# A change to a kernel

A Trainium2 kernel in raw Bass. Each change is traced through the code before it is run; then its result is given, and at the end why.

## The inputs

From the reference program:

~~~python
D_MODEL = 1024
BATCH = 1
SEQ = 256
DEPTH = 2
HEAD_DIM = 64
ROPE_THETA = 10000.0
Q_BLOCK = 128
LN_EPS = 1e-5
A_HEADS = 4
A_KV_RANK = 128
A_IDX_HEADS = 4
A_IDX_DIM = 64
A_TOPK_MAX = 256
B_HEADS = 4
B_BLOCK = 256
B_TOPK_BLOCKS = 3
C_HEADS = 8
C_KV_HEADS = 2
C_WINDOW = 128
N_BRANCH = 3
A_W = A_HEADS * HEAD_DIM
B_W = B_HEADS * HEAD_DIM
C_W = C_HEADS * HEAD_DIM
MIX_W = A_W + B_W + C_W
IN_SIZES = (A_W, A_KV_RANK, A_IDX_HEADS * A_IDX_DIM, A_IDX_DIM, A_IDX_HEADS,
            B_W, B_W, B_W,
            C_W, C_KV_HEADS * HEAD_DIM, C_KV_HEADS * HEAD_DIM,
            N_BRANCH * D_MODEL)
N_IN = sum(IN_SIZES)
N_EXPERTS = 16
N_GROUPS = 4
EXPERTS_PER_GROUP = N_EXPERTS // N_GROUPS
TOP_K = 2
D_EXPERT = 512
DN_ALPHA = (2 * DEPTH) ** 0.25
DN_BETA = (8 * DEPTH) ** -0.25
CHUNK = 64
N_BRANCHES = 3
BRANCH_WIDTH = 512
SB_HEADS = 8
SB_HEAD_DIM = BRANCH_WIDTH // SB_HEADS
CONV_CHANNELS = BRANCH_WIDTH
CONV_WIDTH = 31
GLA_HEADS = 4
GLA_GATE_RANK = 16
def setup_inputs(seed=0):
    out = dict(first_inputs(seed))
    for name, value in second_inputs(seed + 1).items():
        if name != "x":
            out[name + "_2"] = value
    return out
def setup_inputs(seed=0):
    import zlib
    import numpy as np
    out = dict(_drawn_inputs(seed))
    spreads = {}
    factors = {'c_sinks': 4.986, 'conv_ln_b_2': 4.765, 'gla_b_alpha_2': 8.0}
    for name, (base, spread) in spreads.items():
        noise = np.random.default_rng([zlib.crc32(name.encode()), seed]).standard_normal(out[name].shape)
        drawn = base * np.exp(spread * noise) if base else spread * noise
        out[name] = __import__('jax').numpy.asarray(drawn.astype(out[name].dtype))
    for name, factor in factors.items():
        out[name] = (out[name] * factor).astype(out[name].dtype)
    return out
~~~

## The kernel

This version passes the check below. Parts that the changes do not touch are left out, as marked.

~~~python
from contextlib import ExitStack
import concourse.bass as bass
from concourse import mybir
F32 = mybir.dt.float32
F32R = mybir.dt.float32r
I32 = mybir.dt.int32
ALU = mybir.AluOpType
ACT = mybir.ActivationFunctionType
AX = mybir.AxisListType
P = 128
DM = 1024
TT = 2
DEPTH = 2
DH = 64
# ... lines 15 to 49 left out
XT_LAYER2 = 22
XT_ALL2 = 17
class At:
    def __init__(self, const, *terms):
        self.const, self.terms = const, terms
    def __add__(self, k):
        return At(self.const + k, *self.terms)
    def value(self, scale=1, more=0):
        v = self.const * scale + more
        for reg, step in self.terms:
            v = reg * (step * scale) + v
        return v
    def turn(self, n):
        assert all(step % n == 0 for _, step in self.terms), (self.terms, n)
        return At(self.const // n, *[(reg, step // n) for reg, step in self.terms])
    def slot(self, n):
        return self.const % n
# ... lines 67 to 91 left out
    for i, (grp, tt) in enumerate(groups):
# ... lines 93 to 127 left out
def plan_mixer2():
    t, g, s, steps, fills, done = 4, 2, 0, [], {("proj", 0): 0}, 0
# ... lines 130 to 137 left out
        k, (what, i, half) = next(units)
# ... lines 139 to 243 left out
    earlier = np.where(k < q, 0.0, NEG)
# ... lines 245 to 268 left out
def build(nc, d, const_at, stacks=2):
    d_const, out = d["shape_constants"], d["out_0_dram"]
    n_const = d_const.shape[1]
    with ExitStack() as ctx:
        def sb(name, shape, dt=F32, scope=ctx):
            return scope.enter_context(nc.sbuf_tensor(name, shape, dt))
        def sem(name):
            return ctx.enter_context(nc.semaphore(name))
        g_bank = [ctx.enter_context(nc.psum_tensor(f"g_bank{i}", [P, 512], F32)) for i in range(4)]
# ... lines 278 to 286 left out
        gains = sb("gains", [P, 2, DM])
        stats = sb("stats", [P, TT, 12])
        mean_var = sb("mean_var", [P, TT, 2])
        rstd = sb("rstd", [P, TT])
# ... lines 291 to 394 left out
        lin_qt = gains[:, 0, :].rearrange("p (v h n) -> p v h n", v=2, h=2)
# ... lines 396 to 401 left out
        const_in, x_in, small_in, gains_in, router_in, x_out = (
            sem(n) for n in ("const_in", "x_in", "small_in", "gains_in", "router_in", "x_out"))
        landed = [sem(f"landed{i}") for i in range(2 * RING)]
        fences = {e: sem(f"fence_{i}") for i, e in enumerate(
            (nc.sync.engine, nc.scalar.engine, nc.vector.engine, nc.tensor.engine, nc.gpsimd.engine))}
        credits = sem("credits")
        hi_ready, lo_ready, w_used = sem("hi_ready"), sem("lo_ready"), sem("w_used")
        g_free = [sem(f"g_free{i}") for i in range(4)]
        t_ready, s_ready, s_free = sem("t_ready"), sem("s_ready"), sem("s_free")
        t_free = [sem(f"t_free{i}") for i in range(2)]
        xt_hi_ready, xt_ready, x_ready = sem("xt_hi_ready"), sem("xt_ready"), sem("x_ready")
        qkv_ready, lat_t_ready, kv_lat_ready, rot_ready, rot_t_ready = (
            sem(n) for n in ("qkv_ready", "lat_t_ready", "kv_lat_ready", "rot_ready", "rot_t_ready"))
        kv_lat_done, returned = sem("kv_lat_done"), sem("returned")
        relu_ready, chosen_ready, max_ready, probs_ready, probs_t_ready, attn_ready = (
            sem(n) for n in ("relu_ready", "chosen_ready", "max_ready", "probs_ready", "probs_t_ready", "attn_ready"))
        gate_ready, merged_ready, var_ready, rstd_ready, out_ready, row_out = (
            sem(n) for n in ("gate_ready", "merged_ready", "var_ready", "rstd_ready", "out_ready", "row_out"))
        router_split, aff_ready, in_grp_ready, rounds_ready, onehot_ready, onehot_t_ready, comb_slot_ready = (
            sem(n) for n in ("router_split", "aff_ready", "in_grp_ready", "rounds_ready", "onehot_ready",
                             "onehot_t_ready", "comb_slot_ready"))
        xg_hi_ready, xg_ready, silu_ready, hid_ready, hid_hi_ready, hid_t_ready, y_hi_ready, y_ready = (
            sem(n) for n in ("xg_hi_ready", "xg_ready", "silu_ready", "hid_ready", "hid_hi_ready", "hid_t_ready",
                             "y_hi_ready", "y_ready"))
        (square_ready, normed_ready, up_silu_ready, ffn_hid_ready, ffn_hi_ready, ffn_t_ready, proj_ready, conv_u_ready,
         conv_in_ready, taps_ready, qk_t_ready, logit_ready, soft_ready, log_w_ready, stick_ready, probs_t2_ready,
         branch_ready, conv_y_ready, conv_mid_ready, lr_t_ready, alpha_in_ready, alpha_soft_ready, log_alpha_ready,
         gla_q_ready, decay_ready, k_dec_ready, state_ready, merged2_ready, gate2_ready, pad_ready, mixer_in, alpha_in) = (
            sem(n) for n in (
                "square_ready", "normed_ready", "up_silu_ready", "ffn_hid_ready", "ffn_hi_ready", "ffn_t_ready",
                "proj_ready", "conv_u_ready", "conv_in_ready", "taps_ready", "qk_t_ready", "logit_ready", "soft_ready",
                "log_w_ready", "stick_ready", "probs_t2_ready", "branch_ready", "conv_y_ready", "conv_mid_ready",
                "lr_t_ready", "alpha_in_ready", "alpha_soft_ready", "log_alpha_ready", "gla_q_ready", "decay_ready",
                "k_dec_ready", "state_ready", "merged2_ready", "gate2_ready", "pad_ready", "mixer_in", "alpha_in"))
        conv_ready, decay_k_ready, gla_sq_ready, gla_scaled, gla_r_ready = (
            sem(n) for n in ("conv_ready", "decay_k_ready", "gla_sq_ready", "gla_scaled", "gla_r_ready"))
        wo_ready, first_onehot_ready, const_rest_in, x_tile_in = (
            sem(n) for n in ("wo_ready", "first_onehot_ready", "const_rest_in", "x_tile_in"))
        pre_in, post_in, gla_ready, row_ready = sem("pre_in"), sem("post_in"), sem("gla_ready"), sem("row_ready")
        router_t_ready, comb_ready = sem("router_t_ready"), sem("comb_ready")
        def half_slot(u, h):
            return (2 * u.const + h) % (2 * RING)
        def half_of(ring, u, h):
            hs = half_slot(u, h)
            return ring[:, hs // 2, (hs % 2) * HALF:(hs % 2 + 1) * HALF]
        def unit_is_used(eng, u):
            eng.wait_ge(w_used, u.value(2, 2 * RING + 2))
        def half_is_split(u, h):
            nc.tensor.wait_ge(lo_ready, u.value(2, 2 * RING + 1 + h))
        def split_hi(u, h):
            place = u + h // 2
# ... lines 453 to 455 left out
        def split_lo(u, h):
            nc.vector.wait_ge(hi_ready, u.value(2, 1 + h))
            nc.vector.tensor_tensor(half_of(w_lo, u, h), half_of(w_raw, u, h), half_of(w_hi, u, h).bitcast(F32),
                                    ALU.subtract).then_inc(lo_ready, 1)
        def ahead_of(split):
            def ahead(u, k=0):
                split(u, 2 * k + AHEAD)
                split(u, 2 * k + AHEAD + 1)
            return ahead
        def mm3(dst, a_hi, a_lo, b_hi, b_lo, first, last):
            nc.tensor.matmul(dst, a_hi, b_hi, start=first, stop=False)
            nc.tensor.matmul(dst, a_hi, b_lo, start=False, stop=False)
            return nc.tensor.matmul(dst, a_lo, b_hi, start=False, stop=last)
        def g_wait(f):
            nc.tensor.wait_ge(g_free[f.slot(4)], f.turn(4).value(1, 1))
            return g_bank[f.slot(4)]
# ... lines 472 to 474 left out
        def pe_block(u, f, n=512, halves=(0, 1), between=None):
            for half in halves:
                uu = u + half
                s = uu.slot(RING)
                for h in range(2):
                    half_is_split(uu, h)
                    for tt in range(TT):
                        bank = g_bank[(f + tt).slot(4)] if half or h else g_wait(f + tt)
# ... lines 483 to 490 left out
        def xt_batches(tts, quads):
            return [(tt, kq) for tt in tts for kq in quads]
        def act_xt(t, quads, batches=None):
            for i, (tt, kq) in enumerate(batches or xt_batches(range(TT), range(quads))):
                nc.scalar.wait_ge(t_ready, (t + i).value(1, 1))
                nc.scalar.activation(xt_hi[:, 4 * kq:4 * kq + 4, tt * P:(tt + 1) * P],
                                     t_bank[(t + i).slot(2)][:, :].rearrange("p (a b) -> p a b", a=4),
                                     ACT.Copy).then_inc(xt_hi_ready, 1)
        def dve_xt(t, n, quads, batches=None, each=False, signal=True):
            for i, (tt, kq) in enumerate(batches or xt_batches(range(TT), range(quads))):
                nc.vector.wait_ge(xt_hi_ready, (n + i).value(1, 1))
                nc.vector.tensor_tensor(xt_lo[:, 4 * kq:4 * kq + 4, tt * P:(tt + 1) * P],
                                        t_bank[(t + i).slot(2)][:, :].rearrange("p (a b) -> p a b", a=4),
                                        xt_hi[:, 4 * kq:4 * kq + 4, tt * P:(tt + 1) * P].bitcast(F32),
                                        ALU.subtract).then_inc(t_free[(t + i).slot(2)], 1)
                if each:
                    nc.vector.drain().then_inc(xt_ready, 1)
            if signal and not each:
                nc.vector.drain().then_inc(xt_ready, 1)
# ... lines 510 to 515 left out
        def norm_first(src, dst, tt, gain, gains_at, times=1):
# ... lines 517 to 522 left out
            dve.reciprocal(rstd[:, tt:tt + 1], mean_var[:, tt, 1:2]).then_inc(var_ready, 1)
            dve.wait_ge(gains_in, gains_at)
            for kq in range(2):
                cols = slice(kq * 512, (kq + 1) * 512)
# ... lines 527 to 529 left out
        def norm_second(dst, tt, norm, bias, halves=range(2)):
            dve = nc.vector
            dve.drain()
            dve.wait_ge(rstd_ready, norm.value(1, 1))
            for kq in halves:
                cols = slice(kq * 512, (kq + 1) * 512)
                dve.scalar_tensor_tensor(out=dst[:, tt, cols], in0=dst[:, tt, cols], scalar=rstd[:, tt:tt + 1], in1=bias[:, cols],
                                         op0=ALU.mult, op1=ALU.add).then_inc(row_ready, 1)
        def act_root(norm):
            nc.scalar.activation(root_of[:, :], c("ones", 0, 1), ACT.Sqrt)
            nc.scalar.wait_ge(var_ready, norm.value(1, 1))
            nc.scalar.activation(rstd[:, :], rstd[:, :], ACT.Sqrt).then_inc(rstd_ready, 1)
        def tile_root(tt, norm):
# ... lines 543 to 545 left out
            nc.scalar.activation(rstd[:, tt:tt + 1], rstd[:, tt:tt + 1], ACT.Sqrt).then_inc(rstd_ready, 1)
# ... lines 547 to 566 left out
        def fence(eng):
            eng.sem_inc(fences[eng.engine], 1)
# ... lines 569 to 613 left out
        def _(sp):
            sp.dma_start(const[:, 0:P], d_const[:, 0:P]).then_inc(const_in, 16)
            sp.dma_start(x[:, 0, :], d["x"][:, 0:P, :].rearrange("a p n -> p (a n)")).then_inc(x_in, 16)
            def load(u, src, n=512, k=4):
                s = u.slot(RING)
                dst = w_raw[:, s, :].rearrange("p (k n) -> p k n", k=k)[:, :, 0:n]
                for h in range(2):
# ... lines 621 to 624 left out
                    sp.dma_start(dst[:, a:a + k // 2, :], src[:, a:a + k // 2, :]).then_inc(landed[hs], 16)
# ... lines 626 to 630 left out
            with sp.Fori(0, DEPTH) as l:
# ... lines 632 to 647 left out
                def round_of_experts(rnd):
                    at_r = in_round(l, rnd)
                    def expert(u, what, ex):
                        src = d[f"moe_w_{what}"].rearrange("l e k n -> (l e) k n")
# ... lines 652 to 669 left out
            if stacks == 2:
                done = sp.snap(rho, min_val=0, max_val=4)
                with sp.Fori(0, DEPTH) as l:
                    first, mixer, second = layer2(l, done)
                    def gate_up(u, w, j):
                        for h in range(4):
                            sp.wait_ge(lo_ready, u.value(2, 1 + h))
                            fence(sp)
                            for i, name in enumerate(("gate", "up")):
                                src = d[f"{w}_w_{name}_2"][bass.ds(l, 1), h * 256:(h + 1) * 256, bass.ds(j * 256, 256)]
                                sp.dma_start(half_of(w_raw, u, h).rearrange("p (k n) -> p k n", k=2)[:, :, i * 256:(i + 1) * 256],
                                             src.rearrange("a (k p) n -> p (a k) n", p=P)).then_inc(landed[half_slot(u, h)], 16)
                    def down(u, w, j):
                        src = d[f"{w}_w_down_2"][bass.ds(l, 1), bass.ds(j * 256, 256), :]
# ... lines 684 to 700 left out
                    for blk in range(2):
                        for j, br in enumerate(BRANCH2_ORDER):
                            src = d["w_branch_2"][bass.ds(l, 1), br, :, blk * 512:(blk + 1) * 512]
# ... lines 704 to 712 left out
            for tt in range(TT):
                for nb in range(2):
                    cols = slice(nb * 512, (nb + 1) * 512)
                    if stacks == 2:
                        sp.wait_ge(row_out, 2 * tt + nb + 1)
                    else:
                        sp.wait_ge(x_ready, 2 * DEPTH + 1)
                    sp.dma_start(out[:, tt * P:(tt + 1) * P, cols].rearrange("a p n -> p (a n)"), x[:, tt, cols]).then_inc(x_out, 16)
            sp.wait_ge(x_out, 32 * TT)
        @block.gpsimd
        def _(pool):
# ... lines 724 to 730 left out
            for l in range(DEPTH):
                pool.wait_ge(x_ready, 2 * l + 1)
                fence(pool)
                for i, w in enumerate(("ln1_g", "ln1_b")):
                    pool.dma_start(gains[:, i, :], d[w][bass.ds(l, 1), :].to_broadcast([P, DM])).then_inc(gains_in, 16)
# ... lines 736 to 738 left out
                pool.wait_ge(x_ready, 2 * l + 2)
                fence(pool)
                for i, w in enumerate(("ln2_g", "ln2_b")):
                    pool.dma_start(gains[:, i, :], d[w][bass.ds(l, 1), :].to_broadcast([P, DM])).then_inc(gains_in, 16)
                if stacks == 2 and l == DEPTH - 1:
                    pool.dma_start(first_gain[:, :], d["norm_pre_2"][0:1, 0, :].to_broadcast([P, DM])).then_inc(pre_in, 16)
            if stacks == 2:
                for l in range(DEPTH):
                    for i in range(3):
                        if l or i:
                            pool.wait_ge(normed_ready, 12 * l + (4 * i + 1))
                            fence(pool)
                            pool.dma_start(gains[:, 0, :], d["norm_pre_2"][bass.ds(l, 1), i, :].to_broadcast([P, DM])).then_inc(pre_in, 16)
                        pool.wait_ge(x_ready, 3 * l + (2 * DEPTH + 1 + i))
                        fence(pool)
                        if i == 1:
# ... lines 755 to 770 left out
                            for k in range(TAPS):
                                src = conv_in[:, 3, k:k + TT * P]
# ... lines 773 to 793 left out
                        pool.dma_start(gains[:, 1, :], d["norm_post_2"][bass.ds(l, 1), i, :].to_broadcast([P, DM])).then_inc(post_in, 16)
        @block.scalar
        def _(act):
            act.wait_ge(credits, 3)
            ahead = ahead_of(split_hi)
            def experts(at_r, rnd):
                def run(part, g):
                    count, held = plus(At(0, (rnd, 16)), 0, g, 4), []
                    for what, e, half, place in walk(part, at_r, g):
                        if last_down(part, what, e):
                            held.append(place)
                        elif half is not None:
                            ahead(place)
                            if what == "gate" and half == 1:
# ... lines 808 to 810 left out
                                act.activation(silu_g[:, e % 2, :], g_bank[b][:, :], ACT.Silu).then_inc(g_free[b], 1)
# ... lines 812 to 841 left out
            for l in range(DEPTH):
# ... lines 843 to 852 left out
                for blk in range(5):
# ... lines 854 to 861 left out
                    for tt in range(TT):
                        b = (f + (2 * blk + tt)).slot(4)
                        act.activation(qkv[:, tt, blk * 512:blk * 512 + n], g_bank[b][:, 0:n], ACT.Copy).then_inc(g_free[b], 1)
# ... lines 865 to 873 left out
                    if blk == 4:
                        act.wait_ge(kv_lat_done, l + 1)
                        for tt in range(TT):
                            b = (f + (10 + tt)).slot(4)
                            act.activation(kv_lat[:, tt, :], g_bank[b][:, 0:P], ACT.Copy).then_inc(g_free[b], 1)
                        act.drain().then_inc(kv_lat_ready, 1)
                for st in PLAN1:
# ... lines 881 to 890 left out
                    elif kind == "gate":
# ... lines 892 to 894 left out
                        if half:
                            unit_is_used(act, u + k)
                            for tt in range(TT):
                                b = (f + (12 + 2 * n + tt)).slot(4)
                                act.activation(gate[:, tt, n * 512:(n + 1) * 512], g_bank[b][:, :], ACT.Tanh, scale=0.5).then_inc(g_free[b], 1)
# ... lines 900 to 951 left out
                for tt in range(TT):
                    tile_root(tt, At(2 + tt, (l, 4)))
                    if l < DEPTH - 1:
# ... lines 955 to 960 left out
            for l in range(DEPTH):
                first, mixer, second = layer2(l, done)
                def in_root(i, n, junk):
                    act.wait_ge(x_ready, 3 * l + (2 * DEPTH + 1 + i))
# ... lines 965 to 967 left out
                    act.sem_inc(square_ready, 1)
                    act.wait_ge(var_ready, At(8 + n, (l, 11)).value(1, 1))
                    act.activation(rstd_in[:, :], rstd_in[:, :], ACT.Sqrt)
                    act.drain().then_inc(rstd_ready, 1)
                    act.activation(rstd_half[:, :], rstd_in[:, :], ACT.Copy, scale=0.5)
                    act.drain()
                def hand_over(i, n, u_last, fills, junk, factor, t_next, split):
                    act.activation(root_of[:, :], c("ones", 0, 1), ACT.Sqrt)
                    for tt in range(TT):
                        if tt == 0:
                            act.wait_ge(out_ready, 3 * l + (i + 1))
                        else:
                            for h in range(split, 4):
                                split_hi(u_last + 1, h)
                            unit_is_used(act, u_last)
                        for nb in range(2):
                            act.activation(junk[:, nb * 512:(nb + 1) * 512], g_bank[fills[tt][nb].slot(4)][:, :], ACT.Square,
                                           scale=DM ** -0.5 / factor, accum_out=mean_sq[:, tt, nb:nb + 1])
                            act.drain().then_inc(square_ready, 1)
                        if tt and t_next is not None:
                            act_xt(t_next, 2, [(0, 0), (0, 1)])
                        act.wait_ge(var_ready, At(8 + n + tt, (l, 11)).value(1, 1))
                        act.activation(rstd[:, tt:tt + 1], rstd[:, tt:tt + 1], ACT.Sqrt).then_inc(rstd_ready, 1)
                    if t_next is not None:
                        act_xt(t_next + 2, 2, [(1, 0), (1, 1)])
                    split_hi(u_last + 1, 4)
                def feed_forward(at, i, n, w, t_next):
                    u, f, t = at["u"], at["g"], at["t"]
                    in_root(i, n, ffn_junk[:, :])
                    def silu(u_up, q, banks=s_tiles):
                        unit_is_used(act, u_up)
# ... lines 999 to 1031 left out
                    hand_over(i, n + 1, u + (U_FFN - 1), ffn_fills(f), ffn_junk[:, :], 0.5, t_next, 3)
# ... lines 1033 to 1035 left out
                def proj_out(i, fill):
                    blk = PROJ2_ORDER[i]
                    unit_is_used(act, u + UNITS2.index(("proj", i, 1)))
                    for tt in range(TT):
                        b = (f + (fill + tt)).slot(4)
                        act.activation(proj[:, tt, blk * 512:(blk + 1) * 512], g_bank[b][:, :],
                                       {4: ACT.Sigmoid, 7: ACT.Silu}.get(blk, ACT.Copy),
                                       scale=rstd_in[:, tt:tt + 1]).then_inc(g_free[b], 1)
# ... lines 1044 to 1053 left out
                for st in PLAN2:
# ... lines 1055 to 1059 left out
                    elif kind == "lr_out":
                        unit_is_used(act, u + UNITS2.index(("lr", 0, 0)))
                        b = (f + st["fill"]).slot(4)
                        act.activation(lr_t[:, :], g_bank[b][0:16, 0:TT * P], ACT.Copy).then_inc(g_free[b], 1)
                        act.drain().then_inc(lr_t_ready, 1)
                        act.sem_inc(g_free[(f + (st["fill"] + 1)).slot(4)], 1)
# ... lines 1066 to 1087 left out
                    elif kind == "gate_out":
# ... lines 1089 to 1092 left out
                        for tt in range(TT):
                            b = (f + (st["fill"] + tt)).slot(4)
                            act.activation(gate2[:, tt, n * 512:(n + 1) * 512], g_bank[b][:, :], ACT.Tanh,
                                           scale=rstd_half[:, tt:tt + 1]).then_inc(g_free[b], 1)
# ... lines 1097 to 1161 left out
                    elif kind == "gla_out":
# ... lines 1163 to 1170 left out
                        act.activation(mean_sq8[:, :, :], mean_sq8[:, :, :], ACT.Sqrt).then_inc(rstd_ready, 1)
# ... lines 1172 to 1191 left out
        def _(pe):
# ... lines 1193 to 1208 left out
            def x_quads(t, rows_before, tt, idle=0):
                for kq in range(2):
                    if kq == 0:
                        idle_products(t_wait(t + 2 * tt), idle)
                    pe.wait_ge(row_ready, rows_before + (2 * tt + kq + 1))
                    bank = t_wait(t + (2 * tt + kq))
# ... lines 1215 to 1217 left out
            for l in range(DEPTH):
# ... lines 1219 to 1343 left out
                def out_unit(half, blk, tts):
                    uu = u + (26 + 2 * half + blk)
                    s = uu.slot(RING)
                    for h in range(2):
                        half_is_split(uu, h)
                        for tt in tts:
                            ff = f + (36 + 2 * blk + tt)
                            bank = g_bank[ff.slot(4)] if half or h else g_wait(ff)
# ... lines 1352 to 1358 left out
                for blk in range(2):
                    for half in range(2):
                        uu = u + (22 + 2 * blk + half)
                        s = uu.slot(RING)
                        for h in range(2):
                            half_is_split(uu, h)
                            br, first, stop = ((h, True, True), (2, h == 0, h == 1))[half]
                            for tt in range(TT):
                                ff = f + (24 + 6 * blk + 2 * br + tt)
                                bank = g_wait(ff) if first else g_bank[ff.slot(4)]
# ... lines 1369 to 1414 left out
                with pe.Fori(0, R) as r:
                    at_r = in_round(l, done + r)
                    rnd = done + r
                    def run(part, g):
                        count = plus(At(0, (rnd, 16)), 0, g, 4)
                        for what, e, half, place in walk(part, at_r, g):
                            if what == "gather":
                                src = g if part == "start" else g + 1
# ... lines 1423 to 1456 left out
                            else:
# ... lines 1458 to 1464 left out
                                for h in range(2):
                                    half_is_split(place, h)
                                    if what == "down":
                                        for nb in range(2):
                                            kk, c0 = 2 * half + h, h * DM + nb * 512
                                            last = mm3(s_bank[:, nb * 512:(nb + 1) * 512], hid_t_hi[:, e % 2, kk, :], hid_t_lo[:, e % 2, kk, :],
                                                       w_hi[:, s, c0:c0 + 512], w_lo[:, s, c0:c0 + 512],
                                                       e == 0 and kk == 0, e == EPG - 1 and kk == 3)
                                    else:
                                        ff = expert_fill(at_r, what, g, e)
                                        bank = g_bank[ff.slot(4)] if half or h else g_wait(ff)
# ... lines 1476 to 1481 left out
                    for groups in (range(NG - 1), (NG - 1,)):
                        pe.wait_ge(y_ready, 4 * rnd + (groups[-1] + 1))
                        for i in range(4):
                            tt, nb = i // 2, i % 2
                            ff = at_r["g"] + (32 + i)
                            bank = g_bank[ff.slot(4)] if groups[0] else g_wait(ff)
                            for g in groups:
                                pe.matmul(bank[:, :], onehot_t[:, tt, g, :], y_hi[:, g, nb * 512:(nb + 1) * 512], start=(g == 0), stop=False)
                                last = pe.matmul(bank[:, :], onehot_t[:, tt, g, :], y_lo[:, g, nb * 512:(nb + 1) * 512], start=False, stop=(g == NG - 1))
                            if groups[0]:
                                last.then_inc(returned, 1)
                pe.reg_add(rho, rho, R)
            if stacks < 2:
                return
# ... lines 1496 to 1503 stand in the diff
                            last = pe.transpose(bank[:, j * P:(j + 1) * P], src[:, tt, (4 * kq + j) * P:(4 * kq + j + 1) * P], ident)
                        last.then_inc(t_ready, 1)
                def first_units(u, src, t, i, n_xt, bank_of):
                    if l == 0 and i == 0:
                        idle_products(t_wait(t), 64)
                    xt_quads(src, t, i, 0)
                    for tt in range(TT):
                        bank = bank_of(tt)
                        for half in range(2):
                            uu = u + half
                            s = uu.slot(RING)
                            pe.wait_ge(xt_ready, XT_ALL2 * l + (2 * 10 + n_xt + 2 * tt + half + 1))
                            for h in range(2):
                                half_is_split(uu, h)
                                for k in (2 * h, 2 * h + 1):
                                    kk = 4 * half + k
                                    last = mm3(bank, xt_hi[:, kk, tt * P:(tt + 1) * P], xt_lo[:, kk, tt * P:(tt + 1) * P],
# ... lines 1521 to 1528 stand in the diff
                    def gate_up(uj, sj, halves=(0, 1)):
                        if halves[0] == 0:
                            s_wait(sj)
                        for half in halves:
                            uu = uj + half
                            s = uu.slot(RING)
                            for h in range(2):
                                half_is_split(uu, h)
# ... lines 1537 to 1545 left out
                    def down(uu, q, first_, last_, parts=((0, 0), (1, 0), (0, 1), (1, 1)), b=0):
                        s = uu.slot(RING)
                        pe.wait_ge(ffn_t_ready, q.value(1, 1))
                        for tt, k in parts:
                            half_is_split(uu, k)
                            for nb in range(2):
                                fi = f + (4 + 2 * tt + nb)
                                bank = g_wait(fi) if first_ and k == 0 else g_bank[fi.slot(4)]
                                c0 = k * DM + nb * 512
# ... lines 1555 to 1566 left out
                    first_units(u, ffn_y, t, i, n_xt, lambda tt: g_wait(f + tt)[:, :])
# ... lines 1568 to 1582 left out
                    down(d10, q10, False, True, ((0, 0), (0, 1)), 1).then_inc(out_ready, 1)
# ... lines 1584 to 1597 left out
                for st in PLAN2:
# ... lines 1599 to 1601 left out
                    elif kind == "unit":
                        uu = u + st["k"]
                        s = uu.slot(RING)
                        for h in range(2):
                            half_is_split(uu, h)
                            bank = g_bank[(f + st["fill"]).slot(4)] if h else g_wait(f + st["fill"])
# ... lines 1608 to 1729 left out
                for blk in range(2):
                    for j, br in enumerate(BRANCH2_ORDER):
# ... lines 1732 to 1734 left out
                        for h in range(2):
                            half_is_split(uu, h)
                            for tt in range(TT):
                                ff = f + (32 + 6 * blk + 2 * j + tt)
                                bank = g_bank[ff.slot(4)] if h else g_wait(ff)
# ... lines 1740 to 1749 left out
                def out_unit(half, blk, tts):
                    uu = u + (35 + 2 * half + blk)
                    s = uu.slot(RING)
                    for h in range(2):
                        half_is_split(uu, h)
                        for tt in tts:
                            ff = f + (44 + 2 * blk + tt)
                            bank = g_bank[ff.slot(4)] if half or h else g_wait(ff)
# ... lines 1758 to 1770 left out
                out_unit(1, 1, (0,)).then_inc(out_ready, 1)
# ... lines 1772 to 1775 left out
        def _(dve):
# ... lines 1777 to 1786 left out
            def rope(src, lo, heads):
                dst = rot[:, :, lo:lo + heads * DH].rearrange("p t (h d) -> p t h d", d=DH)
                src = src.rearrange("p t (h d) -> p t h d", d=DH)
# ... lines 1790 to 1813 left out
            def norm_in(dst, layer, i, tt, kq, gain=gains[:, 0, :]):
                if kq == 0:
                    dve.wait_ge(pre_in, 48 * layer + (16 * i + 16))
                dve.drain()
                cols = slice(kq * 512, (kq + 1) * 512)
                dve.tensor_tensor(dst[:, tt, cols], x[:, tt, cols], gain[:, cols], ALU.mult).then_inc(normed_ready, 1)
            rho = dve.alloc_register("rounds_done_dve")
            dve.reg_mov(rho, 0)
            for l in range(DEPTH):
# ... lines 1823 to 1939 left out
                for blk in range(2):
                    for half in range(2):
# ... lines 1942 to 1944 left out
                        for br in ((0, 1) if half == 0 else (2,)):
                            for tt in range(TT):
# ... lines 1947 to 1950 left out
                                dve.scalar_tensor_tensor(out=m_ if br == 0 else gated[:, tt, :], in0=g_, scalar=1.0, in1=g_bank[b][:, :],
                                                         op0=ALU.add, op1=ALU.mult).then_inc(g_free[b], 1)
# ... lines 1953 to 1962 left out
                for tt in range(TT):
                    for blk in range(2):
# ... lines 1965 to 1970 left out
                        dve.scalar_tensor_tensor(out=xs, in0=xs, scalar=2 * ALPHA, in1=g_bank[b][:, :], op0=ALU.mult,
                                                 op1=ALU.add).then_inc(g_free[b], 1)
# ... lines 1973 to 1977 left out
                dve.drain().then_inc(x_ready, 1)
# ... lines 1979 to 2048 left out
                with dve.Fori(0, R) as r:
                    at_r = in_round(l, done + r)
                    rnd = done + r
                    def run(part, g):
                        count, held = plus(At(0, (rnd, 16)), 0, g, 4), []
                        for what, e, half, place in walk(part, at_r, g):
                            if last_down(part, what, e):
                                held.append(place)
                            elif half is not None:
                                ahead(place)
                                if what == "up" and half == 1:
# ... lines 2060 to 2062 left out
                                    dve.scalar_tensor_tensor(out=hid[:, e % 2, :], in0=g_bank[b][:, :],
                                                             scalar=comb_slot[:, bass.ds(g * EPG + e, 1)], in1=silu_g[:, e % 2, :],
                                                             op0=ALU.mult, op1=ALU.mult).then_inc(g_free[b], 1)
# ... lines 2066 to 2078 left out
                            elif what == "weights":
                                dve.wait_ge(comb_slot_ready, rnd + 1)
                                fence(dve)
# ... lines 2082 to 2094 left out
                    for i in range(4):
                        tt, nb = i // 2, i % 2
                        b = (at_r["g"] + (32 + i)).slot(4)
                        dve.wait_ge(returned, 4 * rnd + (i + 1))
                        a_ = acc[:, tt, nb * 512:(nb + 1) * 512]
                        dve.tensor_tensor(a_, a_, g_bank[b][:, :], ALU.add).then_inc(g_free[b], 1)
# ... lines 2101 to 2103 left out
                gain, bias = gains[:, 0, :], gains[:, 1, :]
                if l < DEPTH - 1:
                    t_next, n_next = layer1(l + 1, done)["t"], At(0, (l + 1, 16))
                elif stacks == 2:
                    t_next, n_next = layer2(0, done)[0]["t"], At(16 * DEPTH)
                for tt in range(TT):
                    for nb in range(2):
                        row_stats(acc, tt, nb)
                    if tt and (stacks == 2 or l < DEPTH - 1):
                        dve_xt(t_next, n_next, 2, TILE[0], each=True)
                    norm_first(acc, x, tt, gain, 64 * l + 64)
                    for kq in range(2):
                        norm_second(x, tt, At(2 + tt, (l, 4)), bias, (kq,))
                        if l == DEPTH - 1 and stacks == 2:
                            norm_in(ffn_y, 0, 0, tt, kq, first_gain)
                    if tt:
                        dve.drain().then_inc(x_ready, 1)
                if stacks == 2 or l < DEPTH - 1:
                    dve_xt(t_next + 2, n_next + 2, 2, TILE[1], each=True)
            if stacks < 2:
                return
            done = dve.snap(rho, min_val=0, max_val=4)
            for l in range(DEPTH):
                first, mixer, second = layer2(l, done)
                def in_root(n, sq):
                    dve.wait_ge(square_ready, 15 * l + (sq + 1))
                    dve.tensor_scalar(rstd_in[:, :], mean_sq[:, :, 0:1].rearrange("p a b -> p (a b)"), RMS_EPS, None, ALU.add)
                    dve.drain()
                    dve.reciprocal(rstd_in[:, :], rstd_in[:, :]).then_inc(var_ready, 1)
                    dve.wait_ge(rstd_ready, At(8 + n, (l, 11)).value(1, 1))
# ... lines 2134 to 2170 stand in the diff
                    q0 = At(w * FB, (l, 2 * FB))
                    def hidden(q, banks=s_tiles):
                        dve.wait_ge(up_silu_ready, q.value(1, 1))
                        for tt in range(TT):
                            dve.scalar_tensor_tensor(out=ffn_hid[:, tt, :], in0=banks[tt][:, 256:512],
                                                     scalar=rstd_in[:, tt:tt + 1], in1=ffn_silu[:, tt, :], op0=ALU.mult, op1=ALU.mult)
                        dve.drain().then_inc(ffn_hid_ready, 1)
                        if banks is s_tiles:
                            dve.sem_inc(s_free, 1)
                    def hid_t(tj, q, b=0):
                        for tt in range(TT):
                            tf = tj + tt
                            dve.wait_ge(ffn_hi_ready, q.value(2, tt + 1))
                            part = slice(tt * P, (tt + 1) * P)
# ... lines 2185 to 2190 left out
                    for fill in range(4):
                        dve.sem_inc(g_free[(f + fill).slot(4)], 1)
# ... lines 2193 to 2208 left out
                    split_lo(u + (U_FFN - 2), AHEAD)
                    hid_t(t + (2 + 2 * FB), q0 + (FB - 1), 1)
                    split_lo(u + (U_FFN - 2), AHEAD + 1)
                    hand_over(i, n + 1, sq + 1, u + (U_FFN - 1), ffn_y, ffn_fills(f), 0.5, 1, nxt, 3)
# ... lines 2213 to 2215 left out
                def convolve(a, b):
                    for k in range(a, b):
                        dve.drain()
                        for ch in range(3):
                            src = conv_in[:, ch, k:k + TT * P]
                            if k == 0:
                                dve.tensor_scalar(conv_y[:, ch, :], src, taps[:, ch, 0:1], taps[:, ch, TAPS:TAPS + 1], ALU.mult, ALU.add)
                            else:
                                dve.scalar_tensor_tensor(out=conv_y[:, ch, :], in0=src, scalar=taps[:, ch, k:k + 1], in1=conv_y[:, ch, :],
# ... lines 2225 to 2229 left out
                for st in PLAN2:
# ... lines 2231 to 2270 left out
                    elif kind == "conv_back":
# ... lines 2272 to 2282 left out
                        dve.reciprocal(rstd[:, :], mean_var[:, :, 1:2].rearrange("p a b -> p (a b)")).then_inc(var_ready, 1)
# ... lines 2284 to 2287 left out
                    elif kind == "conv_root":
                        dve.wait_ge(rstd_ready, At(8 + 5, (l, 11)).value(1, 1))
# ... lines 2290 to 2346 left out
                for pad in (30, 31):
                    dve.sem_inc(g_free[(f + pad).slot(4)], 1)
                for blk in range(2):
                    for j, br in enumerate(BRANCH2_ORDER):
# ... lines 2351 to 2355 left out
                        for tt in range(TT):
# ... lines 2357 to 2361 left out
                            dve.scalar_tensor_tensor(out=m_ if j == 0 else tmp, in0=g_, scalar=1.0, in1=g_bank[b][:, :],
                                                     op0=ALU.add, op1=ALU.mult).then_inc(g_free[b], 1)
# ... lines 2364 to 2391 left out
~~~

## The check

Each version is built for the chip and then run in the instruction-level simulator with its race detector on. The run must end, and the outputs must be finite and agree with the reference within bounds. A version can fail by a data race, a semaphore race, a deadlock, NaN or inf, wrong values, a read of memory that it has not written, or a refusal by the build. The simulator fills memory that was never written with NaN and refuses most reads of bytes that still belong to an earlier tile. The race detector takes semaphore waits and drains, with what follows from them, as order. Queue order serves between TensorE's matmuls and transposes, except in the row-tile case below; on another engine it does not order a compute instruction's write after an earlier compute instruction's read, whatever the distance. It also counts as data races, when nothing orders them, two engines on one PSUM bank and 32-partition quadrant, reads included; two matmuls from different row tiles of one tiling mode into one bank and quadrant; and two Pool instructions in which different Q7 cores both read or both write the same 16 partitions, the cores being counted from each operand's start partition. A wait on an engine's compute instruction covers its earlier compute instructions. Most reads of SBUF or PSUM bytes last written under another tensor's name are refused, padding included.

## Change 1, to the kernel above

~~~diff
--- before.py
+++ after.py
@@ -1496,8 +1496,8 @@
             done = pe.snap(rho, min_val=0, max_val=4)
             for l in range(DEPTH):
                 first, mixer, second = layer2(l, done)
-                def xt_quads(src, t, i, tt):
-                    for kq in range(2):
+                def xt_quads(src, t, i, tt, kqs=(0, 1)):
+                    for kq in kqs:
                         pe.wait_ge(normed_ready, 12 * l + (4 * i + 2 * tt + kq + 2))
                         bank = t_wait(t + (2 * tt + kq))
                         for j in range(4):
@@ -1521,8 +1521,8 @@
                                                w_hi[:, s, k * 512:(k + 1) * 512], w_lo[:, s, k * 512:(k + 1) * 512], kk == 0, kk == 7)
                                 if tt == TT - 1:
                                     last.then_inc(w_used, 1)
-                                elif half == 1 and h == 0:
-                                    xt_quads(src, t, i, 1)
+                                elif half == 1:
+                                    xt_quads(src, t, i, 1, (h,))
                 def feed_forward(at, i, w, n_xt):
                     u, f, t, s0 = at["u"], at["g"], at["t"], at["s"]
                     q0 = At(w * FB, (l, 2 * FB))
@@ -2134,37 +2134,56 @@
                     fence(dve)
                 def hand_over(i, n, sq, u_last, dst, fills, factor, times, nxt, split):
                     dve.wait_ge(post_in, 48 * l + (16 * i + 16))
-                    for tt in range(TT):
-                        def scaled(nb):
-                            cols = slice(nb * 512, (nb + 1) * 512)
-                            b = fills[tt][nb].slot(4)
-                            dve.tensor_tensor(dst[:, tt, cols], g_bank[b][:, :], gains[:, 1, cols], ALU.mult).then_inc(g_free[b], 1)
-                        dve.wait_ge(square_ready, 15 * l + (sq + 2 * tt + 1))
-                        scaled(0)
+                    def scaled(tt, nb):
+                        cols = slice(nb * 512, (nb + 1) * 512)
+                        return dve.tensor_tensor(dst[:, tt, cols], g_bank[fills[tt][nb].slot(4)][:, :], gains[:, 1, cols], ALU.mult)
+                    def root_in(tt):
                         dve.wait_ge(square_ready, 15 * l + (sq + 2 * tt + 2))
                         dve.scalar_tensor_tensor(out=rstd[:, tt:tt + 1], in0=mean_sq[:, tt, 0:1], scalar=RMS_EPS * (times / factor) ** 2,
                                                  in1=mean_sq[:, tt, 1:2], op0=ALU.add, op1=ALU.add)
-                        dve.drain()
+                        dve.drain().then_inc(g_free[fills[tt][1].slot(4)], 1)
                         dve.reciprocal(rstd[:, tt:tt + 1], rstd[:, tt:tt + 1]).then_inc(var_ready, 1)
-                        scaled(1)
-                        dve.drain()
-                        dve.wait_ge(rstd_ready, At(8 + n + tt, (l, 11)).value(1, 1))
-                        for nb in range(2):
-                            cols = slice(nb * 512, (nb + 1) * 512)
-                            dve.scalar_tensor_tensor(out=x[:, tt, cols], in0=dst[:, tt, cols], scalar=rstd[:, tt:tt + 1], in1=x[:, tt, cols],
-                                                     op0=ALU.mult, op1=ALU.add)
-                            if nxt is None:
-                                dve.drain().then_inc(row_out, 1)
-                            else:
-                                dst_next, layer, i_next, t_next, n_xt = nxt
-                                norm_in(dst_next, layer, i_next, tt, nb)
-                        if tt == TT - 1:
-                            dve.drain().then_inc(x_ready, 1)
-                        if tt == 0 and split < 3:
-                            split_lo(u_last + 1, 2)
-                        if nxt is not None:
-                            dve_xt(t_next + 2 * tt, At(16 * DEPTH + n_xt + 2 * tt, (layer, XT_LAYER2)), 2, [(tt, 0), (tt, 1)], each=True)
-                        split_lo(u_last + 1, 3 + tt)
+                    def added(tt, nb):
+                        cols = slice(nb * 512, (nb + 1) * 512)
+                        if nb == 0:
+                            dve.drain()
+                            dve.wait_ge(rstd_ready, At(8 + n + tt, (l, 11)).value(1, 1))
+                        dve.scalar_tensor_tensor(out=x[:, tt, cols], in0=dst[:, tt, cols], scalar=rstd[:, tt:tt + 1], in1=x[:, tt, cols],
+                                                 op0=ALU.mult, op1=ALU.add)
+                        if nxt is None:
+                            dve.drain().then_inc(row_out, 1)
+                        else:
+                            norm_in(nxt[0], nxt[1], nxt[2], tt, nb)
+                    def next_lo(tt, kq):
+                        _, layer, _, t_next, n_xt = nxt
+                        dve_xt(t_next + (2 * tt + kq), At(16 * DEPTH + n_xt + 2 * tt + kq, (layer, XT_LAYER2)), 2, [(tt, kq)], each=True)
+                    dve.wait_ge(out_ready, 3 * l + (i + 1))
+                    fence(dve)
+                    scaled(0, 1)
+                    dve.wait_ge(square_ready, 15 * l + (sq + 1))
+                    scaled(0, 0).then_inc(g_free[fills[0][0].slot(4)], 1)
+                    root_in(0)
+                    added(0, 0)
+                    added(0, 1)
+                    unit_is_used(dve, u_last)
+                    fence(dve)
+                    scaled(1, 1)
+                    if nxt is not None:
+                        next_lo(0, 0)
+                    root_in(1)
+                    if nxt is not None:
+                        next_lo(0, 1)
+                    if split < 3:
+                        split_lo(u_last + 1, 2)
+                    scaled(1, 0).then_inc(g_free[fills[1][0].slot(4)], 1)
+                    added(1, 0)
+                    split_lo(u_last + 1, 3)
+                    added(1, 1)
+                    dve.drain().then_inc(x_ready, 1)
+                    if nxt is not None:
+                        next_lo(1, 0)
+                        next_lo(1, 1)
+                    split_lo(u_last + 1, 4)
                 def feed_forward(at, n, sq, i, w, nxt):
                     u, f, t = at["u"], at["g"], at["t"]
                     in_root(n, sq)
~~~

### Trace

1. The hunks, in order.
- Hunk 1 (PE): `xt_quads` gains `kqs`; it touches `normed_ready`, `t_wait`, `t_bank`, `t_ready`. The default keeps `xt_quads(src, t, i, 0)` as before.
- Hunk 2 (PE): in `first_units`, the tile-1 transposes are split: quad 0 after (half 1, h 0), quad 1 after (half 1, h 1).
- Hunk 3 (DVE): `hand_over` is unrolled. New waits are `out_ready` and `unit_is_used(dve, u_last)`, each with `fence(dve)`. `scaled(tt, 1)` moves ahead of the `square_ready` waits. The `g_free` increment of `fills[tt][1]` moves onto the drain in `root_in`. `dve_xt` is called per quad; `split_lo` calls move. Touched: `g_bank`, `dst`, `x`, `rstd`, `mean_sq`, `gains[:, 1]`, `t_bank`, `xt_lo`.

2. Hunks 1 and 2. `t_ready` increments still come for t+0, t+1, t+2, t+3 in that order. The `normed_ready` waits for tile 1 at l = 0, i = 1 are 4+2+0+2 = 8 and 9, as before. The +2 against four `norm_in` increments per step implies one credit given in lines left out. Quad 1 needs `t_wait(t + 3)`, which follows `t_free` from `next_lo(0, 1)`. That call waits on `xt_hi_ready` for t+1, which needs only tile 0's transposes. No cycle lies on this side.

3. Semaphore counts in hunk 3. Each of the four fills gets one `g_free` increment: two on `scaled(tt, 0)`, two on the drain in `root_in(tt)`. `var_ready` gets 2, `x_ready` 1, `normed_ready` or `row_out` 4 in the order (0,0), (0,1), (1,0), (1,1). `xt_ready` gets 4. `split_lo` runs in order 2 (if `split < 3`), 3, 4. `next_lo` indices `n_xt + 2*tt + kq` reproduce the old `n + i`. The totals match the old code.

4. The banks that ScalarE reads in its own `hand_over`, which is unchanged:
`act.wait_ge(out_ready, 3 * l + (i + 1))`, then for nb = 0 and nb = 1
`act.activation(junk[...], g_bank[fills[tt][nb].slot(4)][:, :], ACT.Square, ...)` and `act.drain().then_inc(square_ready, 1)`.
From `fi = f + (4 + 2 * tt + nb)` in `down`, the feed-forward fills appear to be f+4..f+7, four distinct banks; `ffn_fills` itself is left out. Both engines read all 128 partitions and 512 columns. With base B = 15*l + sq, the drains give B+1 after bank (0,0), B+2 after (0,1), B+3 after (1,0), B+4 after (1,1).

5. The old order on DVE. `scaled(0)` followed the wait B + 2tt + 1 and `scaled(1)` followed the wait B + 2tt + 2. Each DVE read of a bank came after ScalarE's drained read of that bank.

6. The new order, tile 0, first trip (l = 0, i = 0). DVE runs `dve.wait_ge(out_ready, 1)`, `fence(dve)`, `scaled(0, 1)`. ScalarE is released by the same value of `out_ready`, reads bank (0,0), drains, and reads bank (0,1). Is DVE's read of (0,1) after ScalarE's? The wait B+2 now stands in `root_in(0)`, two steps later, so it is not. Is ScalarE's read after DVE's? Between its `out_ready` wait and the second Square, ScalarE has only its own drain. Its first wait on DVE is `var_ready`, which comes after both Squares. Neither direction is ordered by a printed line.

7. Does `fence(dve)` supply the order? Its printed line is `eng.sem_inc(fences[eng.engine], 1)`; lines 569 onward are left out. It stands before `scaled(0, 1)`, so it cannot signal that read's completion. The printed ScalarE `hand_over` holds no wait on `fences` and no new increment. The suspicion stays open.

8. What the clash is. The Trainium skill, "PSUM — Partial Sum Buffer", states that two different engines on one bank and quadrant at once raise `PSUM_COLLISION`, a ScalarE read against a VectorE read included, and that colliding readers mostly get wrong data. The change relies on timing: DVE reads (0,1) while ScalarE is busy on (0,0). The two reads of 512 columns start together and take comparable time, so a miss in time is possible but not enforced. The check counts semaphore waits and drains as order and counts two engines on one bank and quadrant, reads included, as a data race. Bank `fills[0][1]` is such a case on every schedule.

9. Tile 1 repeats it. DVE runs `unit_is_used(dve, u_last)`, `fence(dve)`, `scaled(1, 1)`; the last `square_ready` value seen is B+2, while ScalarE's read of (1,1) ends at B+4. ScalarE's path is `split_hi`, `unit_is_used(act, u_last)`, two Squares. Lines of `split_hi` are left out, but DVE's next `lo_ready` increment comes after `root_in(1)`, which waits for B+4, so ScalarE cannot be waiting on it there without hanging. With `nxt` set, `next_lo(0, 0)` increments `t_free` and `xt_ready` after the read, and ScalarE waits on neither before its Squares. The middle trips (i = 1, 2) and the last (l = 1, i = 2, `out_ready` 6, `nxt` None) have the same shape.

10. A cycle on tile 1. `next_lo(0, 0)` waits on `xt_hi_ready` from `act_xt(t_next, 2, [(0, 0), (0, 1)])`. In ScalarE's loop that call sits inside `for tt`, after both Squares of tile 1 and before the `var_ready` wait for tile 1. It needs `t_ready`, hence `normed_ready` from `added(0, 0)` and `added(0, 1)`, already issued, and PE past `u_last`. DVE then passes `root_in(1)` at B+4 and raises `var_ready`. `unit_is_used(dve, u_last)` needs the splits of `u_last`, issued before `hand_over`, and ScalarE already waits on the same value. No deadlock follows.

11. The remaining accesses. `scaled(0, 0)` follows the wait B+1; ScalarE is then on (0,1), another bank. `scaled(1, 0)` follows B+4 through `root_in(1)`. The moved `g_free` increment rides on a drain after the wait B+2tt+2, so PE's reuse follows both reads. PE's writes precede the new reads through `out_ready` and `w_used`. `added(tt, 0)` drains before reading `dst` and `rstd`; `added(1, 1)` reads `dst` written by `scaled(1, 1)` before that drain. `norm_in` drains before reading `x`. `dst` at tile 1 is written while PE transposes tile 0 of `nxt[0]`, which are other bytes. `scaled` has one PSUM input, which is legal for VectorE. No new tensor is allocated.

12. Weighing. Counts balance, the build meets no new kind of operand, and no wait cycle appears. The fault is the unordered pair on one PSUM bank: `scaled(0, 1)` on VectorE against the nb = 1 Square on ScalarE, repeated for tile 1. It should be met at the first `hand_over` of the second stack (l = 0, i = 0), before any output is compared. The forecast is a data race, reported as a PSUM bank conflict.

Verdict before the run: it fails with a data race (chance of passing: 7 in 100).

### Result

The version failed with a data race.

~~~text
PsumBankConflict: PSUM bank conflict (core 0): Activation READ(g_bank1) and the earlier DVE READ(g_bank1) both use PSUM bank 1, partitions 0-31, and nothing orders them: the earlier instruction is DVE instruction #1317 and engine Activation is only synchronized with DVE instructions through #1315.
Prior Instruction I-22862 : DVE TensorTensor out=[dt.float32@ffn_y_set+512:[[2048, 128], [1, 512]]] in=[dt.float32@g_bank1_set:[[512, 128], [1, 512]], dt.float32@gains_set+1536:[[2048, 128], [1, 512]]] op=AluOpType.mult 
Current Instruction I-6241 : ACT Activation out=[dt.float32@ffn_junk_set+512:[[1024, 128], [1, 512]], dt.float32@mean_sq_set+1:[[4, 128], [1, 1]]] in=[dt.float32@g_bank1_set:[[512, 128], [1, 512]], 0, 0.0625, 0] func=ActivationFunctionType.Square 
~~~

## Trying a fix

Steps 6 and 8 found it: DVE #1317 is `scaled(0, 1)` on g_bank1, I-6241 ScalarE's nb = 1 Square, synchronized only through #1315. Step 9 gives tile 1. ScalarE must wait for each early read's completion; moving `scaled(tt, 1)` back would undo the overlap.

~~~diff
--- before.py
+++ after.py
@@ -440,4 +440,5 @@
         pre_in, post_in, gla_ready, row_ready = sem("pre_in"), sem("post_in"), sem("gla_ready"), sem("row_ready")
         router_t_ready, comb_ready = sem("router_t_ready"), sem("comb_ready")
+        early_read = sem("early_read")
         def half_slot(u, h):
             return (2 * u.const + h) % (2 * RING)
@@ -982,4 +983,6 @@
                             unit_is_used(act, u_last)
                         for nb in range(2):
+                            if nb == 1:
+                                act.wait_ge(early_read, 6 * l + (2 * i + tt + 1))
                             act.activation(junk[:, nb * 512:(nb + 1) * 512], g_bank[fills[tt][nb].slot(4)][:, :], ACT.Square,
                                            scale=DM ** -0.5 / factor, accum_out=mean_sq[:, tt, nb:nb + 1])
@@ -2160,5 +2163,5 @@
                     dve.wait_ge(out_ready, 3 * l + (i + 1))
                     fence(dve)
-                    scaled(0, 1)
+                    scaled(0, 1).then_inc(early_read, 1)
                     dve.wait_ge(square_ready, 15 * l + (sq + 1))
                     scaled(0, 0).then_inc(g_free[fills[0][0].slot(4)], 1)
@@ -2168,5 +2171,5 @@
                     unit_is_used(dve, u_last)
                     fence(dve)
-                    scaled(1, 1)
+                    scaled(1, 1).then_inc(early_read, 1)
                     if nxt is not None:
                         next_lo(0, 0)
~~~

Each nb = 1 Square now follows DVE's completed read of that bank. Counts run 1 to 12 over two layers, three steps and two tiles, all from DVE in order. No wait cycle appears: before `scaled(1, 1)` DVE needs only tile 0's root and `u_last`, both available without the waiting Square. One more semaphore should fit. The risk is a second fault hidden in the left-out mixer lines or the moved splits; passing is likelier. Chance of passing: 82 in 100.

The patched version passed the check.

The run bears out the missing order: with ScalarE waiting for the early reads, the check passes, though the patched version was not run on a chip. This cures the fault. Each nb = 1 Square can no longer start before `scaled(tt, 1)` completes; the change's early reads stay. The forecast's "needs only tile 0's root and `u_last`" is false: `norm_in` also waits on `pre_in`, and `hand_over` on `post_in` and `out_ready`. The tile-1 signal was not tested alone.

## Why change 1 failed

The check's description and the Trainium skill, "PSUM — Partial Sum Buffer", give the rule: two engines on one bank and quadrant collide, reads included. Before the change the `square_ready` wait, 15 * l + (sq + 2 * tt + 2), kept VectorE's read behind ScalarE's drained Square. By that page a chip would be harmed when the reads overlap: `PSUM_COLLISION`, status 1004, and mostly wrong data for the readers; not run.

The trace in hindsight. Step 6 decided it, with step 8 supplying the rule; both hold. Step 7's doubt about `fence` is settled: it gives this pair no order. Step 4 guessed the banks from `down` with `ffn_fills` left out; the message confirms only `g_bank1` for nb = 1. Step 2's credit on `normed_ready` and step 9's reading of `split_hi` rested on left-out lines. Step 2's "needs only tile 0's transposes" is false: ScalarE signals `xt_hi_ready` for t+1 from an `act_xt` call that stands behind its wait on `u_last` and both tile 1 Squares, as step 10 partly shows. Step 12's first trip (l = 0, i = 0) is likely; the message names a feed-forward tile 0 but no trip. The tile-1 pair of step 9 was not reported; the patched version orders it through `scaled(1, 1).then_inc(early_read, 1)`.

To carry over. When a PSUM access is moved ahead of the wait that placed it after another engine's access, read or write, to the same bank and 32-partition quadrant, check that a semaphore still orders the two in one direction or the other. A shared wait on the producer releases both readers together and does not order them.
